# A change to a kernel

A Trainium2 kernel in raw Bass. Each change is traced through the code before it is run; then its result is given, and at the end why.

## The inputs

From the reference program:

~~~python
D_MODEL = 1024
BATCH = 1
SEQ = 256
DEPTH = 2
HEAD_DIM = 64
ROT_DIM = HEAD_DIM // 4
ROPE_THETA = 500000.0
NORM_EPS = 1e-6
NEG_INF = -1e30
MOBA_HEADS = 8
MOBA_BLOCK = 256
MOBA_TOPK = 3
MOBA_Q_CHUNK = 32
NSA_HEADS = 8
NSA_KV_HEADS = 2
NSA_GROUP = NSA_HEADS // NSA_KV_HEADS
NSA_CMP_LEN = 32
NSA_CMP_STRIDE = 16
NSA_CMP_HIDDEN = 256
NSA_SEL_BLOCK = 64
NSA_SEL_TOPK = 16
NSA_WINDOW = 512
NSA_Q_CHUNK = 32
NSA_FORCE = 1e4
DIFF_HEADS = 8
DIFF_QK_DIM = HEAD_DIM
DIFF_V_DIM = 2 * HEAD_DIM
DIFF_Q_CHUNK = 128
FFN_HIDDEN = -(-8 * D_MODEL // (3 * 256)) * 256
MOBA_W = MOBA_HEADS * HEAD_DIM
NSA_Q_W = NSA_HEADS * HEAD_DIM
NSA_KV_W = 3 * 2 * NSA_KV_HEADS * HEAD_DIM
NSA_GATE_W = 3 * NSA_HEADS
SPARSE_IN = 3 * MOBA_W + NSA_Q_W + NSA_KV_W + NSA_GATE_W
SPARSE_SPLITS = [MOBA_W, 2 * MOBA_W, 3 * MOBA_W, 3 * MOBA_W + NSA_Q_W, 3 * MOBA_W + NSA_Q_W + NSA_KV_W]
SPARSE_OUT = MOBA_W + NSA_Q_W
DIFF_OUT = DIFF_HEADS * DIFF_V_DIM
GRID_W = 64
CTX_LEN = 256
def setup_inputs(seed=0):
    out = dict(first_inputs(seed))
    for name, value in second_inputs(seed + 1).items():
        if name != "x":
            out[name + "_2"] = value
    return out
def setup_inputs(seed=0):
    import zlib
    import numpy as np
    out = dict(_drawn_inputs(seed))
    spreads = {}
    factors = {'attn_norm': 4.057,
     'moba_q_norm': 8.0,
     'moba_k_norm': 8.0,
     'nsa_q_norm': 8.0,
     'nsa_k_norm': 8.0,
     'nsa_cmp_pos': 7.296,
     'diff_q_norm': 8.0,
     'diff_k_norm': 8.0,
     'diff_out_norm': 5.885,
     'ctx_2': 4.216,
     'norm_g_2': 4.592,
     'pool_scale_2': 8.0,
     'attn_q_g_2': 28.529,
     'attn_k_g_2': 27.093,
     'final_g_2': 8.243}
    for name, (base, spread) in spreads.items():
        noise = np.random.default_rng([zlib.crc32(name.encode()), seed]).standard_normal(out[name].shape)
        drawn = base * np.exp(spread * noise) if base else spread * noise
        out[name] = __import__('jax').numpy.asarray(drawn.astype(out[name].dtype))
    for name, factor in factors.items():
        out[name] = (out[name] * factor).astype(out[name].dtype)
    return out
~~~

## The kernel

This version passes the check below. Parts that the changes do not touch are left out, as marked.

~~~python
from contextlib import ExitStack
import numpy as np
import concourse.bass as bass
from concourse import mybir
F32 = mybir.dt.float32
F32R = mybir.dt.float32r
BF16 = mybir.dt.bfloat16
I32 = mybir.dt.int32
ALU = mybir.AluOpType
ACT = mybir.ActivationFunctionType
AX = mybir.AxisListType.X
P = 128
D = 1024
S = 256
TT = S // P
KT = D // P
F1 = 2816
F2 = 4096
HD = 64
HD2 = 128
SP_IN = 2840
NCMP = 15
# ... lines 23 to 78 left out
def build(nc, x, c, positions, ada_w, ada_b, attn_norm, ffn_norm, ffn_w_gate, ffn_w_up, ffn_w_down,
# ... lines 80 to 85 left out
    with stack:
# ... lines 87 to 89 left out
        def sem(name):
            if name not in sems:
                sems[name] = stack.enter_context(nc.semaphore(name))
            return sems[name]
        res = sb("res", [P, 2, TT, D])
        hT_hi = sb("hT_hi", [P, KT, S], F32R)
        hT_lo = sb("hT_lo", [P, KT, S], F32R)
# ... lines 97 to 100 left out
        whi = sb("whi", [P, 2, 2048], F32R)
        wlo = sb("wlo", [P, 2, 2048], F32R)
        ring = sb("ring", [P, 2, 2048])
        modrow = sb("modrow", [P, 6, 256])
        gate_b = sb("gate_b", [P, D])
# ... lines 106 to 111 left out
        modT = sb("modT", [P, 4, 2, 2, 2, KT])
        modA = sb("modA", [P, 4, 2, 2, KT])
# ... lines 114 to 124 left out
        rstat = sb("rstat", [P, 64])
# ... lines 126 to 129 left out
        hbuf = sb("hbuf", [P, 2, 512])
# ... lines 131 to 139 left out
        ps = stack.enter_context(nc.psum_tensor("ps", [P, 8, 512], F32))
# ... lines 141 to 143 left out
        def wk(a, n):
            return work[:, a:a + n]
# ... lines 146 to 153 stand in the diff
        qt0 = wk(7728, 5120).rearrange("p (r n) -> p r n", r=20)
        cmp_s = wk(14384, 256).rearrange("p (t h n) -> p t h n", t=TT, h=8)
        cmp_T = wk(14640, 256).rearrange("p (t n) -> p t n", t=TT)
# ... lines 157 to 167 left out
        def seg(name, kind, srcs, count, width=1024):
            base = segs[-1]["base"] + segs[-1]["count"] if segs else 0
# ... lines 170 to 182 left out
        for s_ in range(2):
# ... lines 184 to 192 left out
        by_name = {s_["name"]: s_ for s_ in segs}
# ... lines 194 to 203 left out
        def unit_source(s_, i, k4=None):
# ... lines 205 to 222 left out
        for s_ in segs:
# ... lines 224 to 227 left out
        hid_done, hact_done = sem("hid_done"), sem("hact_done")
# ... lines 229 to 236 left out
        def ring_unit(r):
            if CMP_AT <= r < CMP_AT + 4:
                return "cmp", (r - CMP_AT) // 2, (r - CMP_AT) % 2
            r -= 4 if r >= CMP_AT + 4 else 0
# ... lines 241 to 256 stand in the diff
                src = adaw[l][2 * b * P:(2 * b + 2) * P, :].rearrange("(k p) n -> p k n", p=P)[:, :, bass.ds(at, D)]
                dst = dst.rearrange("p (k n) -> p k n", k=2)
# ... lines 259 to 267 stand in the diff
        for kind_ in PANEL_KIND:
            act_count.append(act_count[-1] + (2 if kind_ == "rows" else 0))
            dve_count.append(dve_count[-1] + (2 if kind_ == "rows" else 4))
# ... lines 271 to 273 left out
        gate_psum, gate_copied = sem("gate_psum"), sem("gate_copied")
        NORMS = [(0, 0, 0), (0, 0, 1), (0, 1, 0), (0, 1, 1), (0, 2, 0), (0, 2, 1), (1, 2, 0), (1, 2, 1),
                 (1, 3, 0), (0, 3, 0), (0, 3, 1)]
        RESIDUALS_BEFORE = [0, 1, 2, 3, 4, 5, 6, 7, 8, 8, 9, 10]
# ... lines 278 to 322 left out
        def _(sp):
# ... lines 324 to 329 left out
            sp.dma_start(params[64:96, :], nsa_cmp_pos[0].rearrange("s (k a) d -> (s k) (a d)", a=2)).then_inc(ld, 16)
            sp.dma_start(params[96:104, :], c.rearrange("b (k n) -> (b k) n", n=P)).then_inc(ld, 16)
            sp.dma_start(params[104:112, :], c_2.rearrange("b (k n) -> (b k) n", n=P)).then_inc(ld, 16)
            sp.dma_start(params[112:120, :], c_ctx_2.rearrange("(k n) -> k n", n=P)).then_inc(ld, 16)
            xl = sem("x_landed")
            sp.dma_start(res[:, 0, :, :], x[0].rearrange("(t p) n -> p t n", p=P)).then_inc(xl, 16)
            sp.dma_start(pos_i[:, :], positions[0].rearrange("(t p) -> p t", p=P), allow_slow_non_contiguous=True).then_inc(xl, 16)
            def weight_dma(s_, i, k4=None):
                u = s_["base"] + i
                slot = u % 4
                if u >= 4 or k4 is not None:
# ... lines 341 to 346 stand in the diff
                    rows = [moba_q_norm[0:1], moba_k_norm[0:1], nsa_q_norm[0:1], nsa_k_norm[0, 0:1], nsa_k_norm[0, 1:2],
                            nsa_k_norm[0, 2:3], diff_q_norm[0:1], diff_k_norm[0:1]]
                    for n, row in enumerate(rows):
                        sp.dma_start(gains[:, n, :], row.to_broadcast([P, HD])).then_inc(g, 16)
                    sp.dma_start(gains2[:, 0, :], attn_q_g_2[0:1].to_broadcast([P, HD2])).then_inc(g, 16)
                    sp.dma_start(gains2[:, 1, :], attn_k_g_2[0:1].to_broadcast([P, HD2])).then_inc(g, 16)
                    sp.dma_start(gain_o[:, :], diff_out_norm[0:1].to_broadcast([P, HD2])).then_inc(g, 16)
                    for n in range(4):
                        sp.dma_start(lam_p[:, n, :], diff_lambda[0, n:n + 1].to_broadcast([P, HD])).then_inc(g, 16)
                    w2 = nsa_cmp_w2[0].rearrange("s (k p) d -> s p k d", p=P)
                    sp.dma_start(w2k[:, :, 0, :], w2[0]).then_inc(g, 16)
# ... lines 358 to 374 left out
        def _(act):
# ... lines 376 to 382 left out
            def link(ins):
                chained[0] += 1
                ins.then_inc(chain, 1)
                act.wait_ge(chain, chained[0])
            def ring_fill(upto):
                while ring_next[0] < min(upto, RING_UNITS):
                    ring_dma(act, ring_next[0])
                    ring_next[0] += 1
# ... lines 391 to 401 left out
            def split_weights(s_, i, k4=None):
# ... lines 403 to 406 left out
                if s_["kind"] == "down":
                    if k4 is None:
                        act.wait_ge(hid_done, hid_base[s_["name"][4:]] + i + 1)
                    at = 512 * i if k4 is None else k4 * 2048 + 512 * i
# ... lines 411 to 413 left out
            def split_unit(u):
                if u < UNITS:
                    s_ = seg_of(u)
                    split_weights(s_, u - s_["base"])
            def hidden_out(s_, i, k4=None):
                u = s_["base"] + i
                tag = s_["name"][2:]
                plus = (lambda v: v) if k4 is None else (lambda v: k4 * (2 if s_["kind"] == "pair" else 4) + v)
                if s_["kind"] == "pair":
                    if i % 2:
                        return
# ... lines 425 to 436 stand in the diff
            def stream(name, hold_last=False):
                s_ = by_name[name]
                if s_["kind"] == "down":
                    act.wait_ge(hid_done, hid_base[name[4:]] + s_["count"])
# ... lines 441 to 473 left out
            def panel_rows(rows, col, width):
                n = panel_no[0]
                act.wait_ge(unit_done, panel_end[n])
                for h in range(2):
                    w = min(512, width - 512 * h)
# ... lines 479 to 507 stand in the diff
                if e > 0:
                    act.wait_ge(dve_emptied, dve_count[res_panels[e - 1] + 1])
                for h in range(2):
                    act.wait_ge(gate_psum, 2 * e + h + 1)
                    nc.scalar.activation(gate_b[:, 512 * h:512 * h + 512], ps[:, D_BANKS[h], :], ACT.Copy).then_inc(gate_copied, 1)
            def turns(stage):
                for g, (_, dst) in enumerate(q_groups(stage)):
                    if g % 2 == 0:
                        act.wait_ge(sem(f"turned{stage}"), g + 1)
                        d = dst if len(dst.shape) == 2 else dst.rearrange("p a b -> p (a b)")
                        nc.scalar.activation(d, ps[:, g % 4, :], ACT.Copy).then_inc(sem(f"turn_act{stage}"), 1)
            def attention(stage):
# ... lines 520 to 539 left out
                def copy_pt(i):
# ... lines 541 to 543 left out
                    if stage == 1:
                        src = ps[:, 4 + i % 2, 0:a.width]
                        dst = a.pt[:, i % 2, 0, :]
                    else:
                        src = ps[:, 4:6, 0:a.width]
                        dst = a.pt[:, i % 2, :, :]
                    nc.scalar.activation(dst, src, ACT.Copy).then_inc(a.pT, 1)
# ... lines 551 to 556 left out
                        ada_step()
# ... lines 558 to 565 stand in the diff
            for n, (blk, col) in enumerate(((0, 96), (1, 104), (1, 112))):
                ins = nc.scalar.activation(cpad[:, blk, :, n // 2:n // 2 + 1], paramT[:, col:col + 8].rearrange("p (k a) -> p k a", a=1), ACT.Silu)
# ... lines 568 to 571 left out
            act.wait_ge(sem("x_landed"), 32)
# ... lines 573 to 579 stand in the diff
                next_panel()
                held_split(f"in0_{n}")
            act.wait_ge(dve_emptied, 6)
# ... lines 583 to 585 left out
            for t in range(TT):
                for y, col, w in ((0, 2048, 4), (2, 2304, 2), (3, 2560, 2)):
                    src = r0[:, t, col:col + w * HD].rearrange("p (g d) -> p g d", d=HD)
                    dst = kd0[:, t, :, :, :].rearrange("p y g n -> p (y g) n")[:, 2 * y:2 * y + w, :].rearrange("p g (u d) -> p g u d", u=2)
# ... lines 590 to 595 stand in the diff
            act.wait_ge(ring_used, c0 + 4)
            act.wait_ge(sem("hidr_zero"), 1)
            for s_ in range(2):
                ins = nc.scalar.activation(hidr[32 * s_:32 * s_ + 30, :], ps[32 * s_:32 * s_ + 30, 0, 0:256], ACT.Silu)
            ins.then_inc(sem("cmp_silu"), 1)
            ring_fill(c0 + 6)
            act.wait_ge(sem("cmp_shift"), 1)
# ... lines 603 to 619 stand in the diff
                panel_rows(r1, 1024 * n, 1024)
                next_panel()
# ... lines 622 to 635 stand in the diff
            stream("down1", hold_last=True)
            next_panel()
            for s_ in range(2):
# ... lines 639 to 684 stand in the diff
            chain = sem("dve_chain")
            step_no = [0]
            panel_no = [0]
            norm_no = [0]
            gate_no = [0]
            def link(ins):
                chained[0] += 1
                ins.then_inc(chain, 1)
                dve.wait_ge(chain, chained[0])
# ... lines 694 to 722 left out
            def split_weights(s_, i, k4=None):
                u = s_["base"] + i
                dve.wait_ge(hi_ready, u + 1 if k4 is None else k4 * 4 + (u + 1))
                if s_["kind"] == "down":
                    at = 512 * i if k4 is None else k4 * 2048 + 512 * i
                    nc.vector.tensor_tensor(act_lo[:, u % 2, :], hid[:, bass.ds(at, 512)], act_hi[:, u % 2, :].bitcast(F32), ALU.subtract)
                w = unit_width(s_)
                nc.vector.tensor_tensor(wlo[:, u % 2, 0:w], wraw[:, u % 4, 0:w], whi[:, u % 2, 0:w].bitcast(F32), ALU.subtract).then_inc(lo_ready, 1)
            def split_unit(u):
                if u < UNITS:
                    s_ = seg_of(u)
                    split_weights(s_, u - s_["base"])
            def hidden_out(s_, i, k4=None):
                if s_["kind"] != "pair" or i % 2 == 0:
                    return
                u = s_["base"] + i
                n = i // 2
                hb = hid_base[s_["name"][2:]]
# ... lines 741 to 747 stand in the diff
                for first, many, ada in loops_of(name):
# ... lines 749 to 778 left out
            def panel_rows(rows, col, width):
                dve.wait_ge(unit_done, panel_end[panel_no[0]])
                panel_no[0] += 1
                for h in range(2):
                    w = min(512, width - 512 * h)
                    nc.vector.tensor_copy(rows[:, 1, col + 512 * h:col + 512 * h + w], ps[:, D_BANKS[2 + h], 0:w]).then_inc(dve_emptied, 1)
            def residual(strm):
# ... lines 786 to 790 left out
                if GATES[e][0] == 2 and GATES[e][2] == 0:
                    dve.wait_ge(sem("pool_gate"), 2 * (GATES[e][1] + 1))
                else:
# ... lines 794 to 816 stand in the diff
                strm, l, f = NORMS[n] if n < len(NORMS) else (0, 0, 0)
                dve.wait_ge(sem("squares"), 2 * (n + 1))
# ... lines 819 to 841 stand in the diff
# ... lines 842 to 949 left out
# ... lines 950 to 956 stand in the diff
            nc.vector.memset(mark[:, :], 0.0).then_inc(hact_done, 2)
# ... lines 958 to 1121 left out
            residual(0)
# ... lines 1123 to 1135 stand in the diff
                stream(f"down2{s_}", hold_last=True)
                residual(s_)
            norm()
# ... lines 1139 to 1172 left out
            dve.wait_ge(sem("xn_ready"), 2 * (len(NORMS) + 1))
            dve.wait_ge(sem("final_landed"), 16)
            for t in range(TT):
                nc.vector.tensor_tensor(xn[:, t, :], xn[:, t, :], wk(0, D), ALU.mult).then_inc(sem("out_ready"), 1)
        @block.tensor
        def _(pe):
            mm = nc.tensor.matmul
            step_no = [0]
            panel_no = [0]
            norm_no = [0]
# ... lines 1183 to 1188 stand in the diff
            def vector_unit(g, j, k=None):
                r = ring_at(g, j)
                if j == 0:
                    if g > 0:
                        pe.wait_ge(mod_rows, g if k is None else k + g)
                    if k is None:
                        bank7_wait()
                ring_wait(pe, r, k)
                for kk in range(2):
# ... lines 1198 to 1204 stand in the diff
                    q, j = step_no[0] // 4, step_no[0] % 4
# ... lines 1206 to 1219 left out
            def three(dst, s_hi, s_lo, m_hi, m_lo, start, stop, skip=False):
                mm(dst, s_hi, m_hi, start=start, stop=False, skip_group_check=skip)
                mm(dst, s_hi, m_lo, start=False, stop=False, skip_group_check=skip)
                return mm(dst, s_lo, m_hi, start=False, stop=stop, skip_group_check=skip)
            def emptied(n, t):
# ... lines 1225 to 1228 left out
                if t == 0:
                    if act_count[n]:
                        pe.wait_ge(act_emptied, act_count[n])
                    if PANEL_KIND[n - 1] == "res":
                        pe.wait_ge(dve_emptied, dve_count[n])
                elif dve_count[n]:
                    pe.wait_ge(dve_emptied, dve_count[n])
            def row_segment(name, ada=False):
# ... lines 1237 to 1240 left out
                for i in range(4):
                    u = s_["base"] + i
# ... lines 1243 to 1248 stand in the diff
                        for kk in range(2):
                            k = 2 * i + kk
                            for h in range(2):
                                wd = min(512, w - 512 * h)
                                c0 = kk * w + 512 * h
# ... lines 1254 to 1259 stand in the diff
                unit_wait(u, k4)
                if s_["kind"] == "pair":
                    which, v, per = (hact_done if i % 2 == 0 else hid_done), hb + i // 2 - 1, 2
                else:
                    which, v, per = hact_done, hb + i - 3, 4
# ... lines 1265 to 1272 stand in the diff
                s_ = by_name[name]
                n = bodies(s_)
                for first, many, ada in loops_of(name):
                    if ada:
                        bank7_wait()
                    with pe.Fori(first, first + many) as k4:
                        for j in range(4):
                            hidden_unit(s_, j, k4)
                            if ada:
# ... lines 1282 to 1287 stand in the diff
                panel_no[0] += 1
# ... lines 1289 to 1292 left out
                pe.wait_ge(hact_done, hb)
                for q in range(4):
                    mm(ps[:, D_BANKS[q], :], zero16[0:1, 0:P], zero16[0:1, :], start=True, stop=False, skip_group_check=True)
                def unit(i, k4=None):
                    u = s_["base"] + i
                    unit_wait(u, k4)
                    for t in range(TT):
                        for kk in range(2):
                            for h in range(2):
                                c0 = kk * 1024 + 512 * h
# ... lines 1303 to 1317 left out
                    unit(i)
# ... lines 1319 to 1342 stand in the diff
                gate_no[0] += 1
                pooled = l == 2 and f == 0
                n = panel_no[0]
                for t in range(TT):
                    emptied(n, t)
                pe.wait_ge(mod_rows, 6 * l + 3 * f + 3)
                for h in range(2):
                    for c_ in range(2):
                        j = 2 * h + c_
                        sl = const("sel1" if strm else "sel0")
                        if c_:
                            pe.wait_ge(sem("gate_half"), gate_no[0] * 2 - 1 + h)
                        ins = mm(ps[:, D_BANKS[h], 256 * c_:256 * (c_ + 1)], sl[32 * j:32 * j + 32, :], modrow[32 * j:32 * j + 32, 2 + 3 * f, :],
                                 start=True, stop=True)
                        ins.then_inc(gate_psum if c_ else sem("gate_half"), 1)
                if pooled:
                    gate_out[0] = (sem("pool_gate"), 2 * strm + 2)
                else:
                    gate_out[0] = (gate_copied, 2 * sum(1 for g in GATES[:e + 1] if not (g[0] == 2 and g[2] == 0)))
# ... lines 1362 to 1372 left out
            def attention(stage):
# ... lines 1374 to 1414 left out
                def values(i):
# ... lines 1416 to 1424 left out
                    else:
                        for m in range(a.maps):
# ... lines 1427 to 1430 left out
                            mm(o[:, 0:w], pt[:, 0:128], v[0], start=True, stop=True)
# ... lines 1432 to 1437 stand in the diff
                    if 1 <= i <= a.steps:
# ... lines 1439 to 1444 left out
            def out_turn(stage):
                rows = out_rows[stage]
# ... lines 1447 to 1456 stand in the diff
            pe.wait_ge(sem("silu_c"), 1)
            pe.wait_ge(sem("cst_r"), 1)
# ... lines 1459 to 1467 stand in the diff
            pe.wait_ge(sem("cmp_blocks"), 1)
            blk = wk(12848, 1024).rearrange("p (s k n) -> p s k n", s=2, k=16)
# ... lines 1470 to 1515 left out
            attention(0)
# ... lines 1517 to 1532 stand in the diff
            columns(1, 1, 11)
# ... lines 1534 to 1550 stand in the diff
                panel_no[0] += 1
                unit_wait(u)
# ... lines 1553 to 1586 stand in the diff
        "sp_w_out", "moba_q_norm", "moba_k_norm", "nsa_q_norm", "nsa_k_norm", "nsa_cmp_pos", "nsa_cmp_w1", "nsa_cmp_w2",
# ... lines 1588 to 1605 left out
~~~

## The check

Each version is built for the chip and then run in the instruction-level simulator with its race detector on. The run must end, and the outputs must be finite and agree with the reference within bounds. A version can fail by a data race, a semaphore race, a deadlock, NaN or inf, wrong values, a read of memory that it has not written, or a refusal by the build. The simulator fills memory that was never written with NaN and refuses most reads of bytes that still belong to an earlier tile.

## Change 1, to the kernel above

~~~diff
--- before.py
+++ after.py
@@ -146,8 +146,10 @@
         ident = const("ident")
         D_BANKS = (4, 5, 6, 2)
         ADA_BANK = 7
+        H_BANKS = (2, 0, 1, 3)
         xn = wk(12288, 2048).rearrange("p (t n) -> p t n", t=TT)
         full = wk(14336, 2048).rearrange("p (k n) -> p k n", k=KT)
+        diag = hbuf[:, 0, 0:2 * P].rearrange("p (t n) -> p t n", t=TT)
         hid = wk(0, 8192)
         r0 = wk(0, TT * SP_IN).rearrange("p (t n) -> p t n", t=TT)
         kd0 = wk(5680, 2048).rearrange("p (t y g n) -> p t y g n", t=TT, y=4, g=2)
@@ -241,16 +243,21 @@
             return "ada", r // 4, r % 4
         STEP_PLAN = [g_ for g_ in range(VECTORS) if g_ < 6 or 9 <= g_ < 12 or g_ >= 21]
         LOOP_PLAN = {"up0": (6, 3), "up1": (12, 5), "down1": (17, 1), "up21": (18, 3)}
+        EARLY = range(2, 8)
         ring_full = [sem("ring_full0"), sem("ring_full1")]
+        early_full = {r: sem(f"early_full{r}") for r in EARLY}
         ring_used = sem("ring_used")
         mod_rows, ada_turn, mod_ready, bias_landed = sem("mod_rows"), sem("ada_turn"), sem("mod_ready"), sem("bias_landed")
+        def ring_view(r):
+            return wk((r - EARLY.start) * 2048, 2048) if r in EARLY else ring[:, r % 2, :]
         def ring_dma(eng, r, k=None):
             if r >= RING_UNITS:
                 return
             kind, a, b = ring_unit(r)
-            if r >= 2:
-                eng.wait_ge(ring_used, r - 1 if k is None else k * 4 + (r - 1))
-            dst = ring[:, r % 2, :]
+            if r >= EARLY.stop:
+                before = r - 1 - (len(EARLY) if r < EARLY.stop + 2 else 0)
+                eng.wait_ge(ring_used, before if k is None else k * 4 + before)
+            dst = ring_view(r)
             if kind == "ada":
                 l, v = a // 6, a % 6
                 at = v * D if k is None else k * D + v * D
@@ -259,9 +266,13 @@
             else:
                 dst = dst.rearrange("p (k e) -> p k e", k=8)
                 src = w1c[a][:, b * 8:(b + 1) * 8, :]
-            eng.dma_start(dst, src).then_inc(ring_full[r % 2], 16)
+            eng.dma_start(dst, src).then_inc(early_full[r] if r in EARLY else ring_full[r % 2], 16)
         def ring_wait(eng, r, k=None):
-            eng.wait_ge(ring_full[r % 2], 16 * (r // 2 + 1) if k is None else k * 32 + 16 * (r // 2 + 1))
+            if r in EARLY:
+                eng.wait_ge(early_full[r], 16)
+                return
+            landed = 16 * (r // 2 + 1 - (len(EARLY) // 2 if r >= EARLY.stop else 0))
+            eng.wait_ge(ring_full[r % 2], landed if k is None else k * 32 + landed)
         PANEL_KIND = ["rows"] * 3 + ["res", "res"] + ["rows"] * 3 + ["res", "res"] + ["res"] * 4 + ["rows"] * 3 + ["res", "res"]
         act_emptied, dve_emptied = sem("act_emptied"), sem("dve_emptied")
         act_count, dve_count = [0], [0]
@@ -341,6 +352,7 @@
                     sp.wait_ge(lo_ready, u - 3 if k4 is None else k4 * 4 + (u - 3))
                 dst = wraw[:, slot, 0:unit_width(s_)].rearrange("p (k n) -> p k n", k=unit_split(s_))
                 sp.dma_start(dst, unit_source(s_, i, k4)).then_inc(raw_full[slot], 16)
+            sp.wait_ge(ring_used, 1)
             for s_ in segs:
                 if s_["name"] == "in0_1":
                     g = sem("gains_landed")
@@ -425,12 +437,12 @@
                     n = i // 2
                     act.wait_ge(unit_done, u + 1 if k4 is None else k4 * 4 + (u + 1))
                     act.wait_ge(hid_done, plus(hid_base[tag] + n - 1))
-                    nc.scalar.activation(hbuf[:, n % 2, :], ps[:, i % 4, :], ACT.Silu).then_inc(hact_done, 1)
+                    nc.scalar.activation(hbuf[:, n % 2, :], ps[:, H_BANKS[i % 4], :], ACT.Silu).then_inc(hact_done, 1)
                 else:
                     act.wait_ge(unit_done, u + 1 if k4 is None else k4 * 4 + (u + 1))
                     b = i % 2
                     act.wait_ge(hid_done, plus(hid_base[tag] + i - 1))
-                    nc.scalar.activation(hbuf[:, b, :], ps[:, i % 4, :], ACT.Relu).then_inc(hact_done, 1)
+                    nc.scalar.activation(hbuf[:, b, :], ps[:, H_BANKS[i % 4], :], ACT.Relu).then_inc(hact_done, 1)
                     act.wait_ge(hact_done, plus(hid_base[tag] + i + 1))
                     at = 512 * i if k4 is None else k4 * 2048 + 512 * i
                     nc.scalar.activation(hid[:, bass.ds(at, 512)], hbuf[:, b, :], ACT.Square).then_inc(hid_done, 1)
@@ -479,29 +491,32 @@
                     nc.scalar.activation(rows[:, 0, col + 512 * h:col + 512 * h + w], ps[:, D_BANKS[h], 0:w], ACT.Copy).then_inc(act_emptied, 1)
             def next_panel():
                 panel_no[0] += 1
-            def norm(src):
+            def norm(spread_gate=False):
                 n = norm_no[0]
                 norm_no[0] += 1
                 strm, l, f = NORMS[n] if n < len(NORMS) else (0, 0, 0)
                 if n > 0:
-                    act.wait_ge(sem("hT_ready"), n)
-                    act.wait_ge(sem("res_ready"), 2 * RESIDUALS_BEFORE[n])
+                    act.wait_ge(sem("hT_ready"), 4 * n)
                 if n == 6:
                     act.wait_ge(sem("ctx_landed"), 16)
                 for t in range(TT):
+                    if n > 0:
+                        act.wait_ge(sem("res_ready"), 2 * RESIDUALS_BEFORE[n] - 1 + t)
                     nc.scalar.activation(xn[:, t, :], res[:, strm, t, :], ACT.Square, accum_out=sums[:, n % 2, t:t + 1]).then_inc(sem("squares"), 1)
                 if n >= len(NORMS):
                     return
-                for b in range(2):
+                if spread_gate:
+                    gate()
+                for b in (1, 3):
                     act.wait_ge(sem("xT_psum"), 4 * n + b + 1)
-                    if b == 0:
+                    if b == 1:
                         act.wait_ge(mod_ready, 2 * l + f + 1)
                     for k in (2 * b, 2 * b + 1):
                         shift = 0.0 if n in (4, 6) else modT[:, l, strm, f, 0, k:k + 1]
-                        ins = nc.scalar.activation(full[:, k, :], ps[:, b, (k % 2) * S:(k % 2 + 1) * S], ACT.Identity,
+                        ins = nc.scalar.activation(full[:, k, :], ps[:, H_BANKS[b], (k % 2) * S:(k % 2 + 1) * S], ACT.Identity,
                                                    bias=shift, scale=modA[:, l, strm, f, k:k + 1])
-                link(ins)
-                nc.scalar.activation(hT_hi[:, 0:4, :], full[:, 0:4, :], ACT.Copy).then_inc(sem("hT_hi_act"), 1)
+                    link(ins)
+                    nc.scalar.activation(hT_hi[:, 2 * b:2 * b + 2, :], full[:, 2 * b:2 * b + 2, :], ACT.Copy).then_inc(sem("hT_hi_act"), 1)
             def gate():
                 e = gate_no[0]
                 gate_no[0] += 1
@@ -558,8 +573,8 @@
             def out_turn(stage):
                 for b in range(4):
                     act.wait_ge(sem(f"out_turned{stage}"), b + 1)
-                    nc.scalar.activation(hT_hi[:, 2 * b:2 * b + 2, :], ps[:, b, :].rearrange("p (k n) -> p k n", k=2), ACT.Copy).then_inc(sem(f"out_hi{stage}"), 1)
-            ring_fill(2)
+                    nc.scalar.activation(hT_hi[:, 2 * b:2 * b + 2, :], ps[:, H_BANKS[b], :].rearrange("p (k n) -> p k n", k=2), ACT.Copy).then_inc(sem(f"out_hi{stage}"), 1)
+            ring_fill(8)
             act.wait_ge(sem("modrow_zero"), 1)
             bias(0)
             act.wait_ge(sem("paramT_ready"), 1)
@@ -573,7 +588,7 @@
             split_unit(0)
             split_unit(1)
             ada_step(8)
-            norm(0)
+            norm()
             for n, w in enumerate((1024, 1024, 792)):
                 row_segment(f"in0_{n}", ada=(n == 0))
                 panel_rows(r0, 1024 * n, w)
@@ -590,6 +605,7 @@
                     for u_ in range(2):
                         ins = nc.scalar.activation(dst[:, :, u_, :], src, ACT.Copy)
             ins.then_inc(sem("doubled"), 1)
+            gate()
             turns(0)
             c0 = CMP_AT
             ring_fill(c0 + 4)
@@ -603,17 +619,15 @@
             nc.scalar.activation(cmp_s, cmp_s, ACT.Exp, scale=float(HD) ** -0.5).then_inc(sem("cmp_exp"), 1)
             attention(0)
             out_turn(0)
-            gate()
             row_segment("out0")
             next_panel()
-            norm(0)
-            gate()
+            norm(spread_gate=True)
             bias(1)
             held_split("out0")
             stream("up0")
             stream("down0", hold_last=True)
             next_panel()
-            norm(0)
+            norm()
             held_split("down0")
             for n in range(3):
                 row_segment(f"in1_{n}")
@@ -622,14 +636,13 @@
                 held_split(f"in1_{n}")
             act.wait_ge(sem("lam_sum"), 1)
             nc.scalar.activation(lam_s[:, 2:4], lam_s[:, 0:2], ACT.Exp).then_inc(sem("lam_exp"), 1)
+            gate()
             turns(1)
             attention(1)
             out_turn(1)
-            gate()
             row_segment("out1", ada=True)
             next_panel()
-            norm(0)
-            gate()
+            norm(spread_gate=True)
             bias(2)
             held_split("out1")
             stream("up1")
@@ -639,46 +652,44 @@
                 act.wait_ge(unit_done, panel_end[9 if s_ == 0 else 11])
                 act.dma_start(wk(0, 2048), pool_mats).then_inc(sem("pool_landed"), 16)
                 act.dma_start(wk(2048, D), pool_scale_2[0:1].to_broadcast([P, D])).then_inc(sem("pool_landed"), 16)
-                norm(s_)
+                norm()
                 if s_ == 0:
                     held_split("down1")
                 else:
                     held_split("down20")
                 gate_no[0] += 1
+                next_panel()
+                norm(spread_gate=True)
                 split_unit(by_name[f"pool{s_}"]["base"] + 2)
-                next_panel()
-                norm(s_)
-                gate()
                 if s_ == 1:
                     bias(3)
                 stream(f"up2{s_}")
                 stream(f"down2{s_}", hold_last=True)
                 next_panel()
-            norm(1)
+            norm()
             held_split("down21")
             row_segment("kvc")
             panel_rows(kvc, 0, 1024)
             next_panel()
-            norm(0)
+            norm()
             held_split("kvc")
             for name, rows in (("kvl", kvl), ("q3", q3)):
                 row_segment(name)
                 panel_rows(rows, 0, 1024)
                 next_panel()
                 held_split(name)
+            gate()
             turns(3)
             attention(3)
             out_turn(3)
-            gate()
             row_segment("out3", ada=True)
             next_panel()
-            norm(0)
-            gate()
+            norm(spread_gate=True)
             held_split("out3")
             stream("up3")
             stream("down3")
             next_panel()
-            norm(0)
+            norm()
         @block.vector
         def _(dve):
             chained = [0]
@@ -741,7 +752,7 @@
                 dve.wait_ge(unit_done, u + 1 if k4 is None else k4 * 4 + (u + 1))
                 dve.wait_ge(hact_done, hb + n + 1 if k4 is None else k4 * 2 + (hb + n + 1))
                 at = 512 * n if k4 is None else k4 * 1024 + 512 * n
-                nc.vector.tensor_tensor(hid[:, bass.ds(at, 512)], ps[:, i % 4, :], hbuf[:, n % 2, :], ALU.mult).then_inc(hid_done, 1)
+                nc.vector.tensor_tensor(hid[:, bass.ds(at, 512)], ps[:, H_BANKS[i % 4], :], hbuf[:, n % 2, :], ALU.mult).then_inc(hid_done, 1)
             def stream(name, hold_last=False):
                 s_ = by_name[name]
                 n = bodies(s_)
@@ -794,23 +805,22 @@
                     dve.wait_ge(gate_copied, 2 * sum(1 for g in GATES[:e + 1] if not (g[0] == 2 and g[2] == 0)))
                 tmp = xn
                 if norm_no[0] > 0:
-                    dve.wait_ge(sem("hT_ready"), norm_no[0])
-                for q in range(4):
-                    t, h = q // 2, q % 2
-                    nc.vector.tensor_tensor(tmp[:, t, 512 * h:512 * h + 512], ps[:, D_BANKS[q], :], gate_b[:, 512 * h:512 * h + 512], ALU.mult).then_inc(dve_emptied, 1)
-                dve.wait_ge(dve_emptied, dve_count[n + 1])
+                    dve.wait_ge(sem("hT_ready"), 4 * norm_no[0])
                 for t in range(TT):
+                    for h in range(2):
+                        nc.vector.tensor_tensor(tmp[:, t, 512 * h:512 * h + 512], ps[:, D_BANKS[2 * t + h], :], gate_b[:, 512 * h:512 * h + 512], ALU.mult).then_inc(dve_emptied, 1)
+                    dve.wait_ge(dve_emptied, dve_count[n + 1] - 2 + 2 * t)
                     nc.vector.tensor_tensor(res[:, strm, t, :], res[:, strm, t, :], tmp[:, t, :], ALU.add).then_inc(sem("res_ready"), 1)
                 dve.wait_ge(sem("res_ready"), 2 * gate_no[0])
             def rsqrt(n):
                 x, y, z = stat[:, 0:n], rstat[:, 0:n], nwt[:, 0:n]
                 link(nc.vector.tensor_scalar(nwt_i[:, 0:n], stat[:, 0:n].bitcast(I32), 1, None, ALU.logical_shift_right))
                 link(nc.vector.tensor_scalar(rstat[:, 0:n].bitcast(I32), nwt_i[:, 0:n], -1.0, float(0x5F3759DF), ALU.mult, ALU.add))
+                nc.vector.tensor_scalar(x, x, -0.5, None, ALU.mult)
                 for _ in range(3):
                     link(nc.vector.tensor_tensor(z, y, y, ALU.mult))
                     link(nc.vector.tensor_tensor(z, z, x, ALU.mult))
-                    link(nc.vector.tensor_scalar(z, z, -0.5, 1.5, ALU.mult, ALU.add))
-                    link(nc.vector.tensor_tensor(y, y, z, ALU.mult))
+                    link(nc.vector.scalar_tensor_tensor(out=y, in0=z, scalar=1.5, in1=y, op0=ALU.add, op1=ALU.mult))
             def norm():
                 n = norm_no[0]
                 norm_no[0] += 1
@@ -819,23 +829,33 @@
                 link(nc.vector.tensor_scalar(stat[:, 0:2], sums[:, n % 2, :], 1.0 / D, EPS, ALU.mult, ALU.add))
                 rsqrt(2)
                 for t in range(TT):
-                    ins = nc.vector.tensor_scalar(xn[:, t, :], res[:, strm, t, :], rstat[:, t:t + 1], None, ALU.mult)
-                    ins.then_inc(sem("xn_ready"), 1)
+                    if n in (4, 6) or n >= len(NORMS):
+                        nc.vector.tensor_scalar(xn[:, t, :], res[:, strm, t, :], rstat[:, t:t + 1], None, ALU.mult).then_inc(sem("xn_ready"), 1)
+                    else:
+                        nc.vector.tensor_scalar(diag[:, t, :], ident, rstat[:, t:t + 1], None, ALU.mult).then_inc(sem("xn_ready"), 1)
                 if n >= len(NORMS):
                     return
-                for b in range(2, 4):
-                    dve.wait_ge(sem("xT_psum"), 4 * n + b + 1)
-                    for k in (2 * b, 2 * b + 1):
-                        src = ps[:, b, (k % 2) * S:(k % 2 + 1) * S]
-                        if n in (4, 6):
-                            ins = nc.vector.tensor_scalar(full[:, k, :], src, modA[:, l, strm, f, k:k + 1], None, ALU.mult)
-                        else:
-                            ins = nc.vector.tensor_scalar(full[:, k, :], src, modA[:, l, strm, f, k:k + 1], modT[:, l, strm, f, 0, k:k + 1], ALU.mult, ALU.add)
-                link(ins)
-                link(nc.vector.tensor_copy(hT_hi[:, 4:8, :], full[:, 4:8, :]))
-                nc.vector.tensor_tensor(hT_lo[:, 4:8, :], full[:, 4:8, :], hT_hi[:, 4:8, :].bitcast(F32), ALU.subtract)
-                dve.wait_ge(sem("hT_hi_act"), n + 1)
-                nc.vector.tensor_tensor(hT_lo[:, 0:4, :], full[:, 0:4, :], hT_hi[:, 0:4, :].bitcast(F32), ALU.subtract).then_inc(sem("hT_ready"), 1)
+                if n in (4, 6):
+                    s_ = (n - 4) // 2
+                    dve.wait_ge(sem("pool_landed"), 32 * (s_ + 1))
+                    for h in range(2):
+                        dve.wait_ge(gate_psum, 2 * (4 + 2 * s_) + h + 1)
+                        nc.vector.tensor_tensor(gate_b[:, 512 * h:512 * h + 512], ps[:, D_BANKS[h], :], wk(2048 + 512 * h, 512), ALU.mult).then_inc(sem("pool_gate"), 1)
+                for b in range(4):
+                    pair = slice(2 * b, 2 * b + 2)
+                    if b % 2 == 0:
+                        dve.wait_ge(sem("xT_psum"), 4 * n + b + 1)
+                        for k in (2 * b, 2 * b + 1):
+                            src = ps[:, H_BANKS[b], (k % 2) * S:(k % 2 + 1) * S]
+                            if n in (4, 6):
+                                ins = nc.vector.tensor_scalar(full[:, k, :], src, modA[:, l, strm, f, k:k + 1], None, ALU.mult)
+                            else:
+                                ins = nc.vector.tensor_scalar(full[:, k, :], src, modA[:, l, strm, f, k:k + 1], modT[:, l, strm, f, 0, k:k + 1], ALU.mult, ALU.add)
+                        link(ins)
+                        link(nc.vector.tensor_copy(hT_hi[:, pair, :], full[:, pair, :]))
+                    else:
+                        dve.wait_ge(sem("hT_hi_act"), 2 * n + b // 2 + 1)
+                    nc.vector.tensor_tensor(hT_lo[:, pair, :], full[:, pair, :], hT_hi[:, pair, :].bitcast(F32), ALU.subtract).then_inc(sem("hT_ready"), 1)
             def head_norm(views, width, sq, gain_aps):
                 a, b = views[0].shape[1], views[0].shape[2]
                 nh = a * b
@@ -950,7 +970,7 @@
             def out_turn(stage):
                 for b in range(4):
                     dve.wait_ge(sem(f"out_hi{stage}"), b + 1)
-                    nc.vector.tensor_tensor(hT_lo[:, 2 * b:2 * b + 2, :], ps[:, b, :].rearrange("p (k n) -> p k n", k=2),
+                    nc.vector.tensor_tensor(hT_lo[:, 2 * b:2 * b + 2, :], ps[:, H_BANKS[b], :].rearrange("p (k n) -> p k n", k=2),
                                             hT_hi[:, 2 * b:2 * b + 2, :].bitcast(F32), ALU.subtract).then_inc(sem(f"out_lo{stage}"), 1)
             nc.vector.memset(params[:, :], 0.0).then_inc(sem("params_zero"), 1)
             nc.vector.memset(zero16[:, :], 0.0).then_inc(hid_done, 2)
@@ -1123,13 +1143,9 @@
             for s_ in range(2):
                 norm()
                 held_split("down1" if s_ == 0 else "down20")
-                dve.wait_ge(sem("pool_landed"), 32 * (s_ + 1))
-                for h in range(2):
-                    dve.wait_ge(gate_psum, 2 * (4 + 2 * s_) + h + 1)
-                    nc.vector.tensor_tensor(gate_b[:, 512 * h:512 * h + 512], ps[:, D_BANKS[h], :], wk(2048 + 512 * h, 512), ALU.mult).then_inc(sem("pool_gate"), 1)
-                split_unit(by_name[f"pool{s_}"]["base"] + 2)
                 residual(s_)
                 norm()
+                split_unit(by_name[f"pool{s_}"]["base"] + 2)
                 stream(f"up2{s_}")
                 if s_ == 1:
                     columns(3, 0)
@@ -1183,6 +1199,10 @@
             gate_no = [0]
             bank7 = [None]
             gate_out = [None]
+            fed = [None]
+            def fed_wait(pair):
+                if fed[0] is not None:
+                    pe.wait_ge(fed[0][0], fed[0][1] + pair + 1)
             def bank7_wait():
                 if bank7[0] is not None:
                     pe.wait_ge(*bank7[0])
@@ -1198,7 +1218,7 @@
                     kt = 2 * j + kk
                     for c_ in range(4):
                         ins = mm(ps[32 * c_:32 * c_ + 32, ADA_BANK, 0:256], cpad[:, 0 if g < 12 else 1, kt, :],
-                                 ring[:, r % 2, kk * D + 256 * c_:kk * D + 256 * (c_ + 1)], start=(kt == 0), stop=(kt == KT - 1))
+                                 ring_view(r)[:, kk * D + 256 * c_:kk * D + 256 * (c_ + 1)], start=(kt == 0), stop=(kt == KT - 1))
                 ins.then_inc(ring_used, 1)
             def ada_step(n=1):
                 for _ in range(n):
@@ -1243,6 +1263,7 @@
                     if ada:
                         ada_step()
                     unit_wait(u)
+                    fed_wait(i)
                     for t in range(TT):
                         if i == 0:
                             emptied(n, t)
@@ -1254,6 +1275,7 @@
                                 ins = three(ps[:, D_BANKS[2 * t + h], 0:wd], hT_hi[:, k, t * P:(t + 1) * P], hT_lo[:, k, t * P:(t + 1) * P],
                                             whi[:, u % 2, c0:c0 + wd], wlo[:, u % 2, c0:c0 + wd], k == 0, k == KT - 1)
                     ins.then_inc(unit_done, 1)
+                fed[0] = None
             def hidden_unit(s_, i, k4=None):
                 u = s_["base"] + i
                 hb = hid_base[s_["name"][2:]]
@@ -1265,8 +1287,10 @@
                 pe.wait_ge(which, v if k4 is None else k4 * per + v)
                 for f in range(2):
                     for k in range(KT):
+                        if i == 0 and f == 0 and k % 2 == 0:
+                            fed_wait(k // 2)
                         c0 = k * 256 + f * P
-                        ins = three(ps[:, i % 4, f * S:(f + 1) * S], whi[:, u % 2, c0:c0 + P], wlo[:, u % 2, c0:c0 + P], hT_hi[:, k, :], hT_lo[:, k, :],
+                        ins = three(ps[:, H_BANKS[i % 4], f * S:(f + 1) * S], whi[:, u % 2, c0:c0 + P], wlo[:, u % 2, c0:c0 + P], hT_hi[:, k, :], hT_lo[:, k, :],
                                     k == 0, k == KT - 1)
                 ins.then_inc(unit_done, 1)
             def up_segment(name):
@@ -1282,6 +1306,7 @@
                                 vector_unit(LOOP_PLAN[name][0], j, k4)
                 for i in range(4 * n, s_["count"]):
                     hidden_unit(s_, i)
+                fed[0] = None
             def down_segment(name):
                 s_ = by_name[name]
                 n0 = panel_no[0]
@@ -1319,24 +1344,22 @@
             def norm():
                 n = norm_no[0]
                 norm_no[0] += 1
+                strm = NORMS[n][0]
                 if n in (4, 6):
                     pe.wait_ge(sem("pool_landed"), 32 * (1 if n == 4 else 2))
-                    pe.wait_ge(sem("xn_ready"), 2 * n + 2)
                 mats = wk(0, 2048).rearrange("p (g j n) -> p g j n", g=4, j=TT)
+                pe.wait_ge(sem("xn_ready"), 2 * n + 2)
                 for b in range(4):
-                    for t in range(TT):
-                        if b == 0:
-                            pe.wait_ge(sem("xn_ready"), 2 * n + t + 1)
-                        for k in (2 * b, 2 * b + 1):
+                    for k in (2 * b, 2 * b + 1):
+                        for t in range(TT):
                             if n in (4, 6):
-                                continue
-                            ins = nc.tensor.transpose(ps[:, b, (k % 2) * S + t * P:(k % 2) * S + (t + 1) * P], xn[:, t, k * P:(k + 1) * P], ident)
-                    if n in (4, 6):
-                        for k in (2 * b, 2 * b + 1):
-                            for t in range(TT):
-                                ins = mm(ps[:, b, (k % 2) * S:(k % 2 + 1) * S], xn[:, t, k * P:(k + 1) * P], mats[:, b, t, :],
+                                ins = mm(ps[:, H_BANKS[b], (k % 2) * S:(k % 2 + 1) * S], xn[:, t, k * P:(k + 1) * P], mats[:, b, t, :],
                                          start=(t == 0), stop=(t == TT - 1))
+                            else:
+                                ins = mm(ps[:, H_BANKS[b], (k % 2) * S + t * P:(k % 2) * S + (t + 1) * P], res[:, strm, t, k * P:(k + 1) * P], diag[:, t, :],
+                                         start=True, stop=True)
                     ins.then_inc(sem("xT_psum"), 1)
+                fed[0] = (sem("hT_ready"), 4 * n)
             def gate():
                 l, strm, f = GATES[gate_no[0]]
                 e = gate_no[0]
@@ -1432,6 +1455,7 @@
                             mm(o[:, w:2 * w], pt[:, 128:256], v[1], start=True, stop=False)
                             ins = mm(o[:, w:2 * w], pt[:, 256:384], v[0], start=False, stop=True)
                     ins.then_inc(a.pv, 1)
+                pe.wait_ge(*gate_out[0])
                 for i in range(a.steps + 2):
                     if i < a.steps:
                         scores(i)
@@ -1447,10 +1471,9 @@
                 for b in range(4):
                     for k in (2 * b, 2 * b + 1):
                         for t in range(TT):
-                            ins = nc.tensor.transpose(ps[:, b, (k % 2) * S + t * P:(k % 2) * S + (t + 1) * P], rows[:, t, k * P:(k + 1) * P], ident)
+                            ins = nc.tensor.transpose(ps[:, H_BANKS[b], (k % 2) * S + t * P:(k % 2) * S + (t + 1) * P], rows[:, t, k * P:(k + 1) * P], ident)
                     ins.then_inc(sem(f"out_turned{stage}"), 1)
-                gate()
-                pe.wait_ge(sem(f"out_lo{stage}"), 4)
+                fed[0] = (sem(f"out_lo{stage}"), 0)
             pe.wait_ge(sem("small_params"), 128)
             nc.tensor.transpose(ps[:, 0, 0:P], params[:, :], ident).then_inc(sem("param_psum"), 1)
             pe.wait_ge(sem("zeros_set"), 1)
@@ -1459,9 +1482,9 @@
             ada_step(8)
             columns(0, 0, 2)
             norm()
-            pe.wait_ge(sem("hT_ready"), 1)
             for n in range(3):
                 row_segment(f"in0_{n}", ada=(n == 0))
+            gate()
             pe.wait_ge(sem("heads0"), 1)
             pe.wait_ge(sem("doubled"), 1)
             turns(0)
@@ -1517,16 +1540,15 @@
             columns(0, 1, 6)
             out_turn(0)
             row_segment("out0")
-            norm()
             gate()
-            pe.wait_ge(sem("hT_ready"), 2)
+            norm()
             up_segment("up0")
             columns(1, 0, 9)
             down_segment("down0")
             norm()
-            pe.wait_ge(sem("hT_ready"), 3)
             for n in range(3):
                 row_segment(f"in1_{n}")
+            gate()
             pe.wait_ge(sem("heads1"), 1)
             turns(1)
             attention(1)
@@ -1534,17 +1556,15 @@
             pe.wait_ge(sem("rows1"), 1)
             out_turn(1)
             row_segment("out1", ada=True)
-            norm()
             gate()
-            pe.wait_ge(sem("hT_ready"), 4)
+            norm()
             up_segment("up1")
             columns(2, 0, 17)
             down_segment("down1")
             columns(2, 1, 18)
             for strm in range(2):
+                gate()
                 norm()
-                gate()
-                pe.wait_ge(sem("hT_ready"), norm_no[0])
                 s_ = by_name[f"pool{strm}"]
                 u = s_["base"]
                 n = panel_no[0]
@@ -1553,34 +1573,33 @@
                 for t in range(TT):
                     emptied(n, t)
                     for g in range(4):
+                        if t == 0:
+                            fed_wait(g)
                         for kk in range(2):
                             k = 2 * g + kk
                             ins = three(ps[:, D_BANKS[2 * t + g // 2], (g % 2) * 256:(g % 2 + 1) * 256], hT_hi[:, k, t * P:(t + 1) * P], hT_lo[:, k, t * P:(t + 1) * P],
                                         whi[:, u % 2, k * 256:(k + 1) * 256], wlo[:, u % 2, k * 256:(k + 1) * 256], kk == 0, kk == 1)
                 ins.then_inc(unit_done, 1)
+                gate()
                 norm()
-                gate()
-                pe.wait_ge(sem("hT_ready"), norm_no[0])
                 up_segment(f"up2{strm}")
                 if strm == 1:
                     columns(3, 0, 21)
                 down_segment(f"down2{strm}")
             norm()
-            pe.wait_ge(sem("hT_ready"), norm_no[0])
             row_segment("kvc")
             norm()
-            pe.wait_ge(sem("hT_ready"), norm_no[0])
             row_segment("kvl")
             row_segment("q3")
+            gate()
             pe.wait_ge(sem("heads3"), 1)
             turns(3)
             attention(3)
             columns(3, 1, 23)
             out_turn(3)
             row_segment("out3", ada=True)
-            norm()
             gate()
-            pe.wait_ge(sem("hT_ready"), norm_no[0])
+            norm()
             up_segment("up3")
             down_segment("down3")
 _INS = ["x", "c", "positions", "ada_w", "ada_b", "attn_norm", "ffn_norm", "ffn_w_gate", "ffn_w_up", "ffn_w_down", "sp_w_in",
~~~

### Trace

1. Hunks in order.
- H_BANKS=(2,0,1,3) is added; `diag` aliases `hbuf[:,0,0:256]`.
- Ring units 2..7 move to `wk(0..12288)` with semaphores `early_full`; ring wait values change.
- SP waits `ring_used>=1` before the weight DMAs.
- ACT and DVE hidden outputs read `H_BANKS[i%4]`.
- ACT norm: per-t `res_ready`, pairs 1 and 3, `hT_ready` times 4, optional gate inside.
- out_turn uses H_BANKS; `ring_fill(8)`; gates move ahead of turns/attention.
- The pool's `split_unit(base+2)` moves on ACT and DVE.
- DVE: residual per t, rsqrt rewritten, norm writes `diag`, pool gate inside norm, pairs 0 and 2.
- PE: `fed_wait`, norm by matmul against `diag`, gates moved, an attention wait on `gate_out`.

2. Ring arithmetic. Units 0 to 7 have no wait, eight distinct destinations. r=8: `before = 8-1-6 = 1`, so unit 0 (slot 0) is consumed. r=9: 2, so unit 1. r=10: 9, so unit 8 is consumed. Landing: r=0 needs 16; r=8 needs 16*(5-3)=32, the second DMA on `ring_full[0]`; r=9 needs 32; r=10 needs 16*(6-3)=48. Each early unit has its own semaphore, so no two in-flight DMAs share one. Closed by `landed`.

3. Do early units collide in work? They fill columns 0..12287; `xn` starts at 12288 and `full` at 14336. ACT and DVE first write `r0` after `unit_done` of panel 0, and PE runs `ada_step(8)` before that. The Trainium skill's tensor page states that matmuls complete in program order, so those reads are over. Whether start-up code in lines 958 to 1121 uses work as scratch is left out.

4. Can SP's `wait_ge(ring_used, 1)` close a cycle? PE unit 0 needs small params (SP, earlier), `silu_c` (ACT, before `split_unit(0)`), `cst_r`, and ring unit 0 (ACT's `ring_fill(8)`). ACT first needs raw weights at `split_unit(0)`, after issuing all of that; x is loaded by SP earlier too. No printed edge returns to SP's weights. The maker of `cst_r` is not printed.

5. Norm maths. `lhsT=res[:,strm,t,k block]`, moving `diag[:,t]`: out[m,n] = sum over p of res[p,m]*rstat[p]*ident[p,n] = res[n,m]*rstat[n]. That is the transpose of normalised x. Operands are SBUF fp32, output 128 columns in one bank. Each matmul has start and stop true; a later start in that bank clears only bits, never data, and nothing accumulates. K is 128, so different row tiles do not meet.

6. Who owns `hbuf[0]`? DVE writes diag after `squares>=2(n+1)`, which follows residuals, which follow the down segment, so earlier hidden readers are finished. PE reads after `xn_ready>=2n+2`. ACT's first Silu or Relu into hbuf[0] waits `unit_done` of a hidden unit issued by PE after the norm. Closed. res is read by PE after DVE's add; the next residual waits a later `unit_done`.

7. Bank 2 is both D_BANKS[3] and H_BANKS[0]. PE norm b=0 writes it after `xn_ready`, and DVE issued its D-bank-2 reads before its norm. Afterwards `row_segment` writes bank 2 at i=0, t=1, h=1, behind `fed_wait(0)`: `hT_ready>=4n+1`. DVE gives that after reading bank 2 for pair 0. Hidden unit 0 writes bank 2 behind the same wait; unit 1 writes bank 0 only after all four pairs were waited for. After out_turn, `out_lo>=1` follows both ACT's and DVE's reads of bank 2. Pool t=0 writes banks 4 and 5; bank 2 comes at t=1 after all four waits.

8. Down segment: does its zeroing of bank 2 meet a late hidden read? With up0 of 22 units, bank 2's last reader moves from i=18 to i=20, an ACT Silu, n=10. The printed `pe.wait_ge(hact_done, hb)` covers it if hb is the full count; hb's definition is left out. The preceding hidden unit guarantees only n=9, so the new code needs n=10 from this wait. A full count is the natural reading; this stays a small residue. Relu segments have 16 units: bank 2's last use moves from 14 to 12, safer.

9. Counts. `hT_ready`: four per norm; ACT waits 4n, residual 4*norm_no, last 44 for 11 norms. `hT_hi_act`: ACT gives 2n+1 (pair 1) and 2n+2 (pair 3); DVE waits `2n + b//2 + 1`, equal to 2n+1 at b=1 and 2n+2 at b=3. `xn_ready` stays two per norm, final 24.

10. Residual by halves: t=0 waits `dve_count[n+1]-2`, exactly two products done; t=1 waits the full count. ACT's square of t=0 overwrites `xn[:,0]` after `res_ready>=2R-1`, given by the add that read it; DVE then writes only `xn[:,1]`. For n=9, R=8 gives 15 and 16, already met.

11. Gates. Gate 0 now precedes turns: it needs `mod_rows>=3`; vectors 0 to 2 are units 0..11, done by ada_step(8) plus four in in0_0. Gate 2 needs 9: up0's plan adds 6 to 8. Gate 8 needs 21: up21 adds 18 to 20. Gate 3 needs 12, gate 9 needs 24, both after the out segment. The gate writes banks 4 and 5; turns use 0 to 3, and attention waits `gate_out` before its first step. Stage 3 expects 14, and ACT has copied seven non-pool gates by then. The compression code between turns(0) and attention(0) is left out in part; its printed bank is 0.

12. ACT's gate inside norm: squares are issued first, so DVE and PE proceed; PE issued the gate before its norm, needing only `emptied` and `mod_rows`. No cycle. `gate_b` reuse waits the prior residual's `dve_emptied`.

13. Pool: DVE norm waits `gate_psum>=9` at n=4 (13 at n=6); PE runs gate before norm, so it arrives. Then `pool_gate` releases banks 4 and 5 before pairs are produced. The scale at wk(2048) has landed by `pool_landed`. ACT and DVE both move `split_unit(base+2)` after the second norm, and neither norm needs that unit.

14. rsqrt: x becomes -0.5x after the shift that read it was linked. z=y*y*x, then y=(z+1.5)*y: Newton's step. The scaling has no link, and the skill warns that DRAIN does not protect a dependent read. Is z*x exposed? Between them stands z=y*y with a link waited; VectorE is strict FIFO, and the vector page says one intervening op or a semaphore removes the staleness. Later use of `stat` by head_norm is not printed.

15. `fed_wait` inside Fori repeats a constant threshold on a rising semaphore, so every trip passes. `full` and hT reuse: the next norm's writes come after PE's `xT_psum`, and after `hT_ready` 4n for ACT.

16. Weighing: no printed line gives a fault. The riskiest new access is PE writing bank 2 as D bank while norm pairs are still in conversion, closed by `fed_wait(i)` with H_BANKS[0]=2. The residue lies in unseen start-up scratch and hb. The forecast is that the check is passed.

Verdict before the run: it passes the check (chance of passing: 83 in 100).

### Result

The version passed the check.

## Why change 1 passed

A near version failed with a data race:

~~~text
PsumBankConflict: PSUM bank conflict (core 0): PE WRITE(ps) and the earlier DVE READ(ps) both use PSUM bank 2, partitions 0-31, and nothing orders them: the earlier instruction is DVE instruction #51 and engine PE is only synchronized with DVE instructions through #48.
[cut]
~~~

From that version to this one (the hunks that bear on the fault; 7 others are left out):

~~~diff
--- before.py
+++ after.py
@@ -147,4 +147,5 @@
         D_BANKS = (4, 5, 6, 2)
         ADA_BANK = 7
+        H_BANKS = (2, 0, 1, 3)
         xn = wk(12288, 2048).rearrange("p (t n) -> p t n", t=TT)
         full = wk(14336, 2048).rearrange("p (k n) -> p k n", k=KT)
@@ -846,5 +847,5 @@
                         dve.wait_ge(sem("xT_psum"), 4 * n + b + 1)
                         for k in (2 * b, 2 * b + 1):
-                            src = ps[:, b, (k % 2) * S:(k % 2 + 1) * S]
+                            src = ps[:, H_BANKS[b], (k % 2) * S:(k % 2 + 1) * S]
                             if n in (4, 6):
                                 ins = nc.vector.tensor_scalar(full[:, k, :], src, modA[:, l, strm, f, k:k + 1], None, ALU.mult)
@@ -1353,8 +1354,8 @@
                         for t in range(TT):
                             if n in (4, 6):
-                                ins = mm(ps[:, b, (k % 2) * S:(k % 2 + 1) * S], xn[:, t, k * P:(k + 1) * P], mats[:, b, t, :],
+                                ins = mm(ps[:, H_BANKS[b], (k % 2) * S:(k % 2 + 1) * S], xn[:, t, k * P:(k + 1) * P], mats[:, b, t, :],
                                          start=(t == 0), stop=(t == TT - 1))
                             else:
-                                ins = mm(ps[:, b, (k % 2) * S + t * P:(k % 2) * S + (t + 1) * P], res[:, strm, t, k * P:(k + 1) * P], diag[:, t, :],
+                                ins = mm(ps[:, H_BANKS[b], (k % 2) * S + t * P:(k % 2) * S + (t + 1) * P], res[:, strm, t, k * P:(k + 1) * P], diag[:, t, :],
                                          start=True, stop=True)
                     ins.then_inc(sem("xT_psum"), 1)
~~~

The tightest place is PSUM bank 2, which is both `D_BANKS[3]` and a bank of the transposed pairs. `row_segment` now starts its first unit behind `fed_wait(0)`, that is `hT_ready` at `4 * n + 1`. In that same unit (i = 0, t = 1, h = 1) it writes bank 2. One increment proves only that DVE has finished pair 0.

With `H_BANKS = (2, 0, 1, 3)`, pair 0 is the one in bank 2. DVE's bank 2 reads therefore precede the `hT_ready` increment that PE waits for.

The near version used `ps[:, b, ...]`, so bank 2 held pair 2, which DVE converts after pairs 0 and 1. Its message fits: PE writes bank 2, the earlier DVE READ #51 uses it, and PE is synchronized only through #48. The message does not print the pair's source lines, so the norm followed by `row_segment` is likely, with `out_turn` open to the same fault (not run separately).

Hidden units use the same table, so unit 0 also writes bank 2 behind `fed_wait(0)`. In the kernel before the change, PE waited for all of `hT_ready` or `out_lo` first.

The rule, two engines on one bank and quadrant must be ordered, stands in the message and in the Trainium skill's PSUM page. The order itself comes from the code.

On a chip. No chip run of this version is shown, and a pass in the simulator leaves that open.

The trace in hindsight. Step 7 decided it: it tied the bank 2 write at i = 0, t = 1, h = 1 to `hT_ready>=4n+1` and to pair 0 in bank 2, and step 16 named that access as the riskiest. The counts hold on recounting: ring waits 1, 2 and 9, `up0` with 22 units, `hT_ready` 44, `xn_ready` 24 and the stage 3 gate value 14. Steps 3, 4, 8, 11 and 14 left doubts on unprinted lines (scratch in `work`, the maker of `cst_r`, the value of `hb`, the compression code, later use of `stat`). The pass settles these for the simulator only.

To carry over. When one wait for a whole tensor is split into waits per pair, check that each PSUM bank the consumer writes early held only pairs already covered by the wait passed so far, `row_segment`'s last D bank included.
